# A change to a kernel

A Trainium2 kernel in raw Bass. Each change is traced through the code before it is run; then its result is given, and at the end why.

## The inputs

From the reference program:

~~~python
D_MODEL = 1024
BATCH = 1
SEQ = 256
DEPTH = 1
SB_HEADS = 8
SB_HEAD_DIM = 64
MLA_HEADS = 8
QK_NOPE_DIM = 64
QK_ROPE_DIM = 32
V_HEAD_DIM = 64
Q_LORA_RANK = 256
KV_LORA_RANK = 128
SB_WIDTH = SB_HEADS * SB_HEAD_DIM
MLA_WIDTH = MLA_HEADS * V_HEAD_DIM
D_MIX = SB_WIDTH + MLA_WIDTH
IN_COLS = 3 * SB_WIDTH + Q_LORA_RANK + KV_LORA_RANK + QK_ROPE_DIM
D_FF = 2816
CONV_WIDTH = 3
PLE_DIM = 256
Q_BLOCK = 128
ROPE_THETA = 10000.0
NORM_EPS = 1e-6
MAX_POS_OFFSET = 4096
CHUNK = 64
D_MIX_2 = D_MODEL
C_CONV = D_MIX_2 // 4
CONV_WIDTH_2 = 31
N_HEADS = 8
HEAD_DIM = 64
D_ATT = N_HEADS * HEAD_DIM
D_Q_LAT = 256
D_KV_LAT = 128
IDX_HEADS = 8
IDX_DIM = 64
TOPK_MAX = 256
C_POOL = D_MIX_2 // 4
POOL_WINDOWS = (2, 4, 8, 16)
POOL_GROUP = C_POOL // 4
N_GROUPS = 4
EXPERTS_PER_GROUP = 8
N_EXPERTS = N_GROUPS * EXPERTS_PER_GROUP
D_EXPERT = 512
MOE_BLOCK = 128
EPS = 1e-6
IN_SPLITS = (C_CONV, C_CONV, D_Q_LAT, D_KV_LAT, IDX_HEADS * IDX_DIM, IDX_DIM, IDX_HEADS, C_POOL)
def setup_inputs(seed=0):
    out = dict(first_inputs(seed))
    for name, value in second_inputs(seed + 1).items():
        if name != "x":
            out[name + "_2"] = value
    return out
def setup_inputs(seed=0):
    import zlib
    import numpy as np
    out = dict(_drawn_inputs(seed))
    spreads = {}
    factors = {'conv_b': 6.183,
     'g_ple_gate': 5.526,
     'b_ple_gate': 8.0,
     'norm1_g_2': 8.0,
     'conv_b_2': 52.749,
     'conv_ln_g_2': 8.0,
     'conv_ln_b_2': 50.986,
     'q_norm_g_2': 8.0,
     'kv_norm_g_2': 8.0,
     'w_uq_2': 3.159,
     'w_uk_2': 3.061,
     'pool_scale_2': 5.623,
     'norm2_g_2': 5.33,
     'router_g_b_2': 8.0,
     'router_e_b_2': 8.0}
    for name, (base, spread) in spreads.items():
        noise = np.random.default_rng([zlib.crc32(name.encode()), seed]).standard_normal(out[name].shape)
        drawn = base * np.exp(spread * noise) if base else spread * noise
        out[name] = __import__('jax').numpy.asarray(drawn.astype(out[name].dtype))
    for name, factor in factors.items():
        out[name] = (out[name] * factor).astype(out[name].dtype)
    return out
~~~

## The kernel

This version passes the check below. Parts that the changes do not touch are left out, as marked.

~~~python
import math
import concourse.bass as bass
from concourse import mybir
from contextlib import ExitStack
import numpy as np
F32 = mybir.dt.float32
F32R = mybir.dt.float32r
I32 = mybir.dt.int32
ALU = mybir.AluOpType
ACT = mybir.ActivationFunctionType
AX = mybir.AxisListType
S = 256
NE = 32
RING = 7
SLOT = 4096
EPS = 1e-6
BIG = 1e30
GONE = -3.4e38
OUTSIDE = -3.0e38
# ... lines 20 to 26 left out
NCOLS = 0
# ... lines 28 to 37 left out
class Queue:
    def __init__(self, sem, serial=False):
        self.sem, self.count, self.items, self.serial = sem, 0, [], serial
    def __call__(self, fn, *waits, inc=1):
        if self.serial and self.count:
            waits += ((self.sem, self.count),)
        waits = tuple(list(w) if isinstance(w, list) else w for w in waits)
        self.items.append((waits, fn, self.sem if inc else None, 1))
        self.count += 1 if inc else 0
        return (self.sem, self.count)
    def dma(self, fn, sem, value, *waits):
        self.items.append((waits, fn, sem, 16))
        return (sem, value)
    def emit(self, eng):
        seen = {}
        def wait(w):
# ... lines 54 to 59 left out
            sem, v = w
            if v > seen.get(id(sem), 0):
                eng.wait_ge(sem, v)
                seen[id(sem)] = v
        for waits, fn, sem, by in self.items:
            for w in waits:
                wait(w)
            ins = fn(eng)
            if sem is not None:
                ins.then_inc(sem, by)
def build(nc, A, out):
    with ExitStack() as ctx:
        def sb(name, shape, dt=F32):
            return ctx.enter_context(nc.sbuf_tensor(name, shape, dt))
        def sem(name):
            return ctx.enter_context(nc.semaphore(name))
        ring = sb("ring", [128, RING * SLOT])
        xT = sb("xT", [128, 2048])
        with nc.sbuf_tensor("fr_h", [128, 2048], F32R) as fr_h:
            pass
        hT = sb("hT", [128, 2048])
        sq = sb("sq", [128, 2048])
        yT = sb("yT", [128, 2048])
        with nc.sbuf_tensor("fr", [128, 17408], F32R) as fr:
            pass
        ar = sb("ar", [128, 17408])
# ... lines 86 to 88 left out
        rb = sb("rb", [128, 2, S])
        sd = sb("sd", [128, 2, S])
        misc = sb("misc", [128, 304])
        ps = ctx.enter_context(nc.psum_tensor("ps", [128, 8, 512], F32))
        pe, act, dve = (Queue(sem(f"s_{n}")) for n in ("pe", "act", "dve"))
        pool = Queue(sem("s_pool"), serial=True)
        sp = Queue(None)
        s_ring = [sem(f"s_ring{i}") for i in range(RING)]
        s_out = sem("s_out")
        def load(name, dst, src, *waits):
            return sp.dma(lambda e: e.dma_start(dst, src), sem(f"s_{name}"), 16, *waits)
        def col(name, k=0, n=1):
            o = COL[name][0] + k
            return cols[:, o:o + n]
# ... lines 103 to 105 left out
        def tile(buf, k, o=0):
            return buf[:, o + k * S:o + (k + 1) * S]
        def bank(b, lo=0, hi=512):
            return ps[:, b, lo:hi]
# ... lines 110 to 112 left out
        class Slot:
            def __init__(self, src, n, extra=None):
                if extra is not None:
                    name, places, waits = extra
                    self.i, self.parts, s_, lo = None, [], sem(f"s_{name}"), 0
                    for c, dst in enumerate(places):
                        hi = lo + dst.shape[1]
                        self.ready = sp.dma(lambda e, dst=dst, lo=lo, hi=hi: e.dma_start(dst, src[:, lo:hi]), s_, 16 * c + 16,
                                            waits)
                        self.parts.append((lo, hi, dst))
                        lo = hi
                    return
                i = turn[0] % RING
                turn[0] += 1
                self.i = i
                uses[i] += 1
                dst = self.mem = ring[:, i * SLOT:i * SLOT + n]
                self.ready = sp.dma(lambda e: e.dma_start(dst, src), s_ring[i], 16 * uses[i], freed[i])
            def ap(self, lo, n):
                if self.i is None:
                    for a, b, m in self.parts:
                        if a <= lo and lo + n <= b:
                            return m[:, lo - a:lo - a + n]
                return self.mem[:, lo:lo + n]
            def free(self, token):
                if self.i is not None:
                    freed[self.i] = token
        def stream(name, j, n=SLOT, extra=None):
            return Slot(A[name][j][:, 0:n], n, extra)
        read = [None] * 8
        nextb = [0]
        def take():
            b = nextb[0] % 8
            nextb[0] += 1
            return b
        def mm(o, l, r, start, stop, *waits, inc=0):
            return pe(lambda e: e.matmul(o, l, r, start=start, stop=stop, skip_group_check=True), *waits, inc=inc)
        def chain(o, pairs, *waits, first=True):
            n = len(pairs)
            for k, p in enumerate(pairs):
                t = mm(o, p[0], p[1], first and k == 0, k == n - 1, list(waits) if k == 0 else None,
                       p[2] if len(p) > 2 else None, inc=int(k == n - 1))
            return t
        def a_copy(o, i, *w, scale=1.0):
            return act(lambda e: e.activation(o, i, ACT.Copy, scale=scale), *w)
        def a_fn(o, i, f, *w, **kw):
            return act(lambda e: e.activation(o, i, f, **kw), *w)
        def v_copy(o, i, *w):
            return dve(lambda e: e.tensor_copy(o, i), *w)
        def v_tt(o, a, b, op, *w):
            return dve(lambda e: e.tensor_tensor(o, a, b, op), *w)
        def v_ts(o, a, s1, s2, op0, op1, *w):
            if op1 is None:
                return dve(lambda e: e.tensor_scalar(o, a, s1, None, op0), *w)
            return dve(lambda e: e.tensor_scalar(o, a, s1, s2, op0, op1), *w)
        def v_stt(o, a, s, b, op0, op1, *w):
            return dve(lambda e: e.scalar_tensor_tensor(out=o, in0=a, scalar=s, in1=b, op0=op0, op1=op1), *w)
        def p_tt(o, a, b, op, *w):
            return pool(lambda e: e.tensor_tensor(o, a, b, op), *w)
# ... lines 172 to 179 left out
        d_cols = load("cols", cols[:, 8:NCOLS], A["cols"][:, 8:NCOLS])
        d_con = load("con", con[:, :], A["con"])
        pos_i = ar[:, 15360:15360 + S].bitcast(I32)
        d_pos = load("pos", pos_i, A["pos"])
        ident, ntri, ones = cn("ident"), cn("ntri"), cn("ones")
        eps = misc[:, 0:1]
        t_eps = dve(lambda e: e.memset(misc[:, 0:1], EPS))
        def norm_scale(src, nt, dim, which, *waits, at=0, b=None):
            t = a_fn(sq[:, at:at + nt * S], src, ACT.Square, *waits)
            b = take() if b is None else b
            t = chain(bank(b, 0, S), [(ones, tile(sq, k, at)) for k in range(nt)], t, read[b], d_con)
            r = rb[:, which, :]
            t = a_fn(sd[:, which, :], bank(b, 0, S), ACT.Sqrt, t, t_eps, bias=eps, scale=1.0 / dim)
            read[b] = t
            return r, dve(lambda e: e.reciprocal(r, sd[:, which, :]), t)
        def apply_norm(dst, src, gain, nt, r, t_r, *waits, at=0):
            out_t = []
# ... lines 197 to 233 stand in the diff
        qn, kvn, cosT, sinT, rt = 12800, 13312, 13568, 13824, 14080
        cond, modp, pA, rxo = 15104, 6144, 16384, 17152
        oT = hT
        def wide(ap, n):
            return ap.rearrange("p (o t) -> p o t", o=1).broadcast_to([128, n, ap.shape[1]])
        def by(ap, n):
# ... lines 240 to 242 left out
        def spread_cond(*waits):
            c = ar[:, cond:cond + 256]
            t = pool(lambda e: e.memset(c, 0.0), *waits)
            t_cond.append(pool(lambda e: e.tensor_copy(by(c, 32)[:, :, 0], silu_c), t, t_silu))
# ... lines 247 to 251 left out
        th = []
# ... lines 253 to 256 left out
        def tiles_of(w, m, nt=8, ncol=512, width=128, src=None, toks=None, at=0):
            src, toks = (hT, th) if src is None else (src, toks)
            return [(w.ap(k * ncol + m, width), tile(src, k, at), toks[k]) for k in range(nt)]
# ... lines 260 to 268 left out
        for name, add, dst in (("sin", 0.0, sinT), ("cos", 0.25, cosT)):
# ... lines 270 to 317 left out
        read[1] = t_rc = v_ts(rcol, ps[:, 1, 0:2], 1.0 / 128, None, ALU.mult, None, t)
        def pair(buf, i, n=768):
            return ar[:, buf + (i % 2) * 768:buf + (i % 2) * 768 + n]
        def strict(ap, *w):
            v = ap.rearrange("p (h n) -> p h n", n=384)
            ts = []
# ... lines 324 to 377 left out
        mod = misc[:, 256:304]
        t_mod, part_of = [], {}
        def mod_slot(j):
            w = stream("modw", j)
            b = 4
            for k in range(8):
                q = 32 * (k % 4)
                t = mm(ps[q:q + 32, b, :], ar[:, cond + 32 * k:cond + 32 * k + 32], w.ap(k * 512, 512), k < 4, k >= 4,
                       w.ready, t_cond[-1], read[b], inc=int(k == 7))
            w.free(t)
            p = ar[:, modp + 512 * (j % 2):modp + 512 * (j % 2) + 512]
            read[b] = t = v_copy(p, bank(b), t, part_of.get(j - 2))
            part_of[j] = t
            if j not in (0, 8):
                mod_sum(j - 1)
        def mod_sum(j):
            p, mb = ar[:, modp + 512 * (j % 2):modp + 512 * (j % 2) + 512], 5
            for i in range(4):
                t = mm(ps[:, mb, i:i + 1], p[:, 128 * i:128 * i + 128], ones[:, 0:1], True, True,
                       part_of[j], read[mb], inc=int(i == 3))
            part_of[j] = t
            read[mb] = t = v_tt(mod[:, 4 * j:4 * j + 4], ps[:, mb, 0:4], col("mod_b", 4 * j, 4), ALU.add, t, d_cols)
            t_mod.append(t)
# ... lines 401 to 404 left out
        chain(bank(bq, 0, S), tiles_of(w, 0, ncol=448), w.ready, read[bq])
        t1 = chain(bank(bq, S, 512), tiles_of(w, 128, ncol=448))
        chain(bank(bk, 0, S), tiles_of(w, 256, ncol=448), read[bk])
# ... lines 408 to 410 left out
        read[bq] = t1 = v_tt(by(lat[:, 0:512], S), by(bank(bq), S), wide(rx0, 2), ALU.mult, t1, t_rx)
        read[bk] = tk = v_tt(lat[:, 512:768], bank(bk, 0, S), rx0, ALU.mult, t2)
# ... lines 413 to 416 left out
        read[bkr] = tb
# ... lines 418 to 433 left out
        r, t_r = norm_scale(lat[:, 0:512], 2, 256, 0, t1, b=4)
# ... lines 435 to 486 left out
        read[OB[1]] = a_copy(oT[:, 512:1024], bank(OB[1]), pv_done[3])
        t_osb.append(read[OB[1]])
        def softmax_heads(score_pair, mask_pair, scale, v, t_vv, bufs, small, fill=None):
# ... lines 490 to 492 left out
            def part1(i):
# ... lines 494 to 503 left out
                for par in range(2):
                    for lo, hi, c in ((0, 128, par), (128, 384, 2 + par)):
                        x = s[:, par * 384 + lo:par * 384 + hi]
                        te.append(a_fn(x, x, ACT.Exp, t3, bias=m[:, 4 + c:5 + c], scale=scale,
                                       accum_out=m[:, 8 + c:9 + c]))
# ... lines 509 to 551 left out
        small = misc[:, 16:48]
        tg = []
        def sb_group():
            r, t_r = norm_scale(oT[:, 0:1024], 4, 512, 0, t_osb, b=5)
            soft_tables()
            tg.extend(apply_norm(hT, hT, lambda k: col("g_grp", k), 4, r, t_r))
# ... lines 558 to 564 stand in the diff
                              ((yT[:, 0:768], yT[:, 768:1536]), (ar[:, pA:pA + 768], sq[:, 1280:2048])), small, mla_fill)):
# ... lines 566 to 618 stand in the diff
        def activate(j, bs, t):
            bufs = []
            for half in range(2):
                b, o, yu = bs[half], 1024 * (j % 2) + 512 * half, []
                for i in range(2):
                    f = 2 * j + i + 22 * half
                    y, u = yT[:, o + S * i:o + S * i + S], ps[:, b, S * i:S * i + S]
                    t1 = a_fn(y, u, ACT.Identity, t, conv_prev[j % 2], d_cols, scale=col("conv_w", 88 + f),
                              bias=col("conv_b", f))
# ... lines 628 to 642 left out
            yield
            t1 = split(g, fr[:, FH + 512 * j:FH + 512 * j + 512], fr[:, FL + 512 * j:FL + 512 * j + 512], p_tt, t1)
            conv_prev[j % 2] = t1
            t_f.extend([t1, t1])
        behind = None
        for j in range(11):
# ... lines 649 to 656 stand in the diff
                    mm(o, wh[:, c], xh, k == 0 and m % 2 == 0, False, t_w, tx[k], read[bs[m // 2]])
                    mm(o, wh[:, c], xl, False, False)
                    t = mm(o, wl[:, c], xh, False, k == 7, inc=int(m == 3))
                wp_free[i] = t
                if behind is not None and k >= 1:
# ... lines 662 to 747 stand in the diff
        rel, work, madd, p2, p4, p8, p16 = 8384, 9920, 10304, 10688, 11232, 11776, 12048
        pu, pmx, sA, wT, rwo, pwo, rbo, utri = 12320, 12864, 13376, 14912, 16448, 16736, 17244, 17280
        t_z = pool(lambda e: e.memset(ar[:, up:up + 576], 0.0), t_x)
# ... lines 751 to 763 stand in the diff
        read[0] = t_u = v_tt(upad[:, :, 30:286], by(bank(0), S), by(gate, S), ALU.mult, tg, t, t_z)
        acc = [ar[:, cacc + S * c:cacc + S * c + S] for c in range(2)]
        t_c = [v_ts(acc[0], upad[:, 0, 0:S], col("conv_k2", 0), col("conv_b2", 0), ALU.mult, ALU.add, t_u, d_cols)]
        for k in range(1, 31):
            t_c[0] = v_stt(acc[0], upad[:, 0, k:k + S], col("conv_k2", k), acc[0], ALU.mult, ALU.add, t_c[0])
        t_c.append(a_fn(acc[1], upad[:, 1, 0:S], ACT.Identity, t_u, d_cols, scale=col("conv_k2", 31), bias=col("conv_b2", 1)))
# ... lines 770 to 791 left out
        read[4] = t_ki = a_copy(ki[64:128, :], ps[0:64, 4, 0:S], t)
# ... lines 793 to 795 left out
        read[5] = t_wi = a_copy(wi, ps[:, 5, 0:16], t)
        t_sc = None
        t_relu = {}
        for i in range(4):
# ... lines 800 to 808 left out
            for par in range(2):
                h = 2 * i + par
                tn = []
                for lo, hi, c in ((0, 128, 0), (128, 384, 1)):
                    o = ar[:, score + lo:score + hi]
                    x = rl[:, par * 384 + lo:par * 384 + hi]
                    s_ = wi[:, 8 * c + h:8 * c + h + 1]
                    if h == 0:
                        tn.append(v_ts(o, x, s_, 0.0, ALU.mult, ALU.add, t, t_wi))
                    else:
                        tn.append(v_stt(o, x, s_, o, ALU.mult, ALU.add, t, t_sc))
# ... lines 820 to 840 stand in the diff
        w.free(t2)
        read[4] = t1 = a_copy(yT[:, 0:512], bank(4), t1)
        tq = a_fn(sq[:, 0:512], yT[:, 0:512], ACT.Square, t1)
        read[6] = tk = a_copy(yT[:, 512:768], bank(6, 0, S), t2)
        tk2 = a_fn(sq[:, 512:768], yT[:, 512:768], ACT.Square, tk)
        w_u = stream("win2", 3, 2048)
        for j in range(2):
            t = chain(bank(7, S * j, S * j + S), tiles_of(w_u, 128 * j, ncol=256), w_u.ready, read[7])
            if j == 0:
# ... lines 850 to 855 stand in the diff
        t_cq = []
        for k in range(2):
            t_cq.append(v_stt(tile(ar, k, cqn), tile(yT, k), col("q_norm", k), bank(5, 0, S), ALU.mult, ALU.mult, t, t1))
# ... lines 859 to 864 stand in the diff
        cvec = ar[:, cacc:cacc + 512]
        t_d = p_tt(by(cvec, S), by(cvec, S), wide(mu, 2), ALU.subtract, t)
        t_dq = a_fn(sq[:, 768:1280], cvec, ACT.Square, t_d)
        UQ, UK, UV, RW = 0, 1024, 2048, 2560
        w = stream("wsm2", 0, 3104)
        t_qu, t_qa = [], []
# ... lines 871 to 891 left out
        rw, pw = ar[:, rwo:rwo + 288], ar[:, pwo:pwo + 256]
        pool(lambda e, w=w: e.tensor_copy(rw, w.mem[:, RW:RW + 288]), w.ready)
        t_rw = pool(lambda e, w=w: e.tensor_copy(pw, w.mem[:, RW + 288:RW + 544]), w.ready)
        w.free([t, t_rw])
        t = over_rows(1, rc, t_rc, read[1])
        read[1] = t_dn = v_tt(by(cvec, S), by(cvec, S), wide(bank(1, 0, S), 2), ALU.mult, t, t_d)
# ... lines 898 to 919 stand in the diff
        t4 = p_tt(pview(p4, 2)[:, :, 16:272], pview(p2, 2)[:, :, 16:272], pview(p2, 2)[:, :, 14:270], ALU.add, t2)
        q4 = pview(p4, 2)[:, 1:2, :]
        t8 = p_tt(pview(p8, 1)[:, :, 16:272], q4[:, :, 16:272], q4[:, :, 12:268], ALU.add, t4)
        q8 = pview(p8, 1)
        t16 = p_tt(pview(p16, 1)[:, :, 16:272], q8[:, :, 16:272], q8[:, :, 8:264], ALU.add, t8)
        tpm = []
        for lo, src, c in ((0, p2, 0), (64, p4, 0), (0, p8, 1), (64, p16, 1)):
# ... lines 927 to 932 left out
        gc = misc[:, 48:56]
# ... lines 934 to 954 left out
        def wout2(i, ks, last=False):
# ... lines 956 to 992 left out
        tt, t_lg, sqd = [], None, []
# ... lines 994 to 1049 left out
        read[LG] = t
        gm, goh, t, t_gm = first_max(lg[:, :, 0:4], 4, t)
        dg = alloc(4)
        t_dg = v_tt(dg, lg[:, :, 0:4], bc(gm, 4), ALU.subtract, t_gm)
        t_dg = a_fn(dg, dg, ACT.Exp, t_dg)
# ... lines 1055 to 1095 left out
        t1 = dve(lambda e: e.tensor_reduce(gs[:, :, 0], dg, AX.X, ALU.add), t_dg)
# ... lines 1097 to 1100 left out
        t1 = v_stt(den, de, 1.0, gs, ALU.add, ALU.mult, t1, t2)
        t1 = dve(lambda e: e.reciprocal(den, den), t1)
        v_tt(oh2, oh2, bc(de, 8), ALU.mult, t2, t_oh2, t)
        gat = alloc(8)
        t2 = v_tt(gat, oh1, oh2, ALU.add, (dve.sem, dve.count))
# ... lines 1106 to 1111 left out
        read[rk] = t
# ... lines 1113 to 1167 left out
        for g in range(NE // 4):
# ... lines 1169 to 1172 left out
            for hbk in range(2):
                for s_ in range(4):
                    j = 12 * g + 4 * hbk + s_
                    w = stream("exps", j, extra=more.get(j))
                    for kk_ in range(2):
                        k = 2 * s_ + kk_
                        for q in range(4):
                            t = mm(ps[32 * q:32 * q + 32, hbk, :], sq[:, x0 + 128 * k + 32 * q:x0 + 128 * k + 32 * q + 32],
                                   w.ap(1024 * q + 512 * kk_, 512), k == 0, k == 7, w.ready, t_xg[g], read[hbk],
                                   inc=int(kk_ == 1 and q == 3))
                    w.free(t)
                if hbk == 0:
                    t_sl = a_fn(ar[:, sl:sl + 512], W1, ACT.Silu, t, t_av, p_w2)
                    read[0] = t_sl
# ... lines 1187 to 1194 stand in the diff
            for k in range(4):
                t = pe(lambda e, k=k: e.transpose(ps[:, 0, 128 * k:128 * k + 128], ar[:, av + 128 * k:av + 128 * k + 128], ident),
                       t_av, read[0], inc=int(k == 3))
            p_aT = t
            read[0] = t_aT = a_copy(ar[:, aT:aT + 512], bank(0), t, p_w2)
            for j in range(2):
                t = pe(lambda e, j=j, g=g: e.transpose(ps[:, 1, 128 * j:128 * j + 128], choice(SG, g)[:, j, :], ident),
# ... lines 1202 to 1225 left out
        others = [Queue(sem(f"o_{n}")) for n in ("pe", "act", "dve")]
        o_ring = [sem(f"o_ring{i}") for i in range(RING)]
        def overflow(pe, act, dve, sp):
# ... lines 1229 to 1235 left out
            def omm(o, l, r, start, stop, *waits, inc=0):
                return pe(lambda e: e.matmul(o, l, r, start=start, stop=stop, skip_group_check=True), *waits, inc=inc)
# ... lines 1238 to 1248 left out
            for n in range(4):
# ... lines 1250 to 1253 left out
                for c in range(4):
                    k = 4 * (n % 2) + c
                    o, x = hT[:, k * S + 128 * (n // 2):k * S + 128 * (n // 2) + 128], ps[:, n, 128 * c:128 * c + 128]
                    t_gT = rd[n] = act(lambda e, o=o, x=x, k=k: e.activation(o, x, ACT.Identity, scale=gc[:, k:k + 1],
                                                                          bias=sh[:, k:k + 1]), t)
            t_gr, t_gb, t_a2, t_sl = [None] * 2, [None] * 2, [None] * 2, [None] * 2
            for ex in range(NE):
# ... lines 1261 to 1282 left out
                for m in range(4):
# ... lines 1284 to 1288 left out
                    t1 = dve(lambda e, s2=s2, a_=a_, m=m, c=c: e.tensor_tensor(a_, s2, ps[:, 2 + m // 2, c:c + S], ALU.mult), t1, t_a2[p])
# ... lines 1290 to 1313 left out
        ends = [(q.sem, q.count) for q in (pe, act, dve, pool)]
# ... lines 1315 to 1322 left out
                with e.If_ne(reg, 0):
                    for s_, n in ends:
                        e.wait_ge(s_, n)
                    over.emit(e)
                    e.wait_ge(*t_end)
            mine.items.append(((), run, None, 0))
# ... lines 1329 to 1334 stand in the diff
                i = 2 * j + n
                t_sq[j, n] = a_fn(hT[:, 512 * i:512 * i + 512], bank(YB[i]), ACT.Square, t_sum[j, n], accum_out=part[:, i:i + 1])
        for j in range(2):
            t = v_tt(whole[:, j:j + 1], part[:, 2 * j:2 * j + 1], part[:, 2 * j + 1:2 * j + 2], ALU.add, t_sq[j, 0], t_sq[j, 1])
            t = a_fn(whole[:, 2 + j:3 + j], whole[:, j:j + 1], ACT.Sqrt, t, t_eps, bias=eps, scale=1.0 / 1024)
            r = whole[:, 4 + j:5 + j]
# ... lines 1341 to 1349 left out
        def _(e):
# ... lines 1351 to 1353 left out
        def _(e):
            pe.emit(e)
        @block.vector
        def _(e):
            dve.emit(e)
        @block.scalar
        def _(e):
            act.emit(e)
        @block.gpsimd
        def _(e):
# ... lines 1364 to 1375 left out
    return out
def lay_out(I):
    L = {k: np.asarray(v) for k, v in I.items()}
    for k in L:
        if L[k].ndim > 1 and L[k].shape[0] == 1 and k not in ("x", "p", "positions", "c_2"):
            L[k] = L[k][0]
# ... lines 1382 to 1387 stand in the diff
    parts = {
        "g_pre_mix": c128(L["g_pre_mix"]), "g_q_lat": c128(L["g_q_lat"]), "g_kv_lat": c128(L["g_kv_lat"]),
        "g_grp": np.concatenate([c128(L["g_grp_sb"]), c128(L["g_grp_mla"])], 1),
        "g_post_mix": c128(L["g_post_mix"]), "g_pre_ffn": c128(L["g_pre_ffn"]),
        "conv_w": np.concatenate([c128(L["conv_w"][i]) for i in range(3)], 1), "conv_b": c128(L["conv_b"]),
        "g_post_ffn": c128(L["g_post_ffn"]), "g_ple_gate": c128(L["g_ple_gate"]), "b_ple_gate": c128(L["b_ple_gate"]),
# ... lines 1394 to 1408 left out
        for half in range(2):
# ... lines 1410 to 1444 left out
    for g in range(4):
        lo = 64 * (g % 2)
# ... lines 1447 to 1451 left out
    for i, nm in enumerate(("exp_w1_2", "exp_w3_2")):
# ... lines 1453 to 1471 left out
~~~

## The check

Each version is built for the chip and then run in the instruction-level simulator with its race detector on. The run must end, and the outputs must be finite and agree with the reference within bounds. A version can fail by a data race, a semaphore race, a deadlock, NaN or inf, wrong values, a read of memory that it has not written, or a refusal by the build. The simulator fills memory that was never written with NaN and refuses most reads of bytes that still belong to an earlier tile.

## Change 1, to the kernel above

~~~diff
--- before.py
+++ after.py
@@ -197,37 +197,6 @@
             for k in range(nt):
                 out_t.append(v_stt(tile(dst, k, at), tile(src, k), gain(k), r, ALU.mult, ALU.mult, t_r, d_cols, *waits))
             return out_t
-        class Norm:
-            def __init__(self, which, b):
-                self.which, self.b, self.n, self.t = which, b, 0, None
-                a_fn(misc[:, 2:3], eps, ACT.Sqrt, t_eps)
-            def square(self, i, src, *waits):
-                return a_fn(sq[:, i * 512:(i + 1) * 512], src, ACT.Square, self.t if i == 0 else None, *waits)
-            def add(self, i, tok):
-                for n in range(2):
-                    k = 2 * i + n
-                    self.t = mm(bank(self.b, 0, S), ones, tile(sq, k), k == 0, k == 7, tok, read[self.b] if k == 0 else None,
-                                d_con, inc=int(n == 1))
-            def end(self):
-                r, d = rb[:, self.which, :], sd[:, self.which, :]
-                read[self.b] = t = a_fn(d, bank(self.b, 0, S), ACT.Sqrt, self.t, t_eps, bias=eps, scale=1.0 / 1024)
-                return r, dve(lambda e: e.reciprocal(r, d), t)
-        def residual(src_banks, gain, r, t_r, nb, fill=()):
-            nx = Norm(1, nb)
-            out, sqd = [], []
-            for i, b in enumerate(src_banks):
-                for n in range(2):
-                    t = v_stt(tile(yT, 2 * i + n), bank(b, n * S, n * S + S), gain(2 * i + n), r, ALU.mult, ALU.mult, t_r, d_cols)
-                read[b] = t
-                o, y = xT[:, i * 512:(i + 1) * 512], yT[:, i * 512:(i + 1) * 512]
-                t = p_tt(o, o, y, ALU.add, t)
-                out.append(t)
-                sqd.append(nx.square(i, o, t))
-            for j in fill:
-                mod_slot(j)
-            for i in range(4):
-                nx.add(i, sqd[i])
-            return out, nx.end()
         qT, kT, vS = 0, 1024, 2048
         sA, sB, wT = 3072, 4608, 6144
         qm, km, vm = 7680, 9728, 11776
@@ -558,7 +527,7 @@
         def mla_fill(i):
             if i == 1:
                 sb_group()
-            elif i < 6:
+            else:
                 mod_slot(i - (i > 1))
         t_om = []
         for j, t in enumerate(softmax_heads(mla_scores, mla_mask, 96 ** -0.5, vm, t_vm,
@@ -566,53 +535,115 @@
             o = oT[:, 1024 + 512 * j:1536 + 512 * j]
             read[OB[j]] = a_copy(o, bank(OB[j]), t)
             t_om.append(a_fn(sq[:, 512 * j:512 * j + 512], o, ACT.Square, read[OB[j]], tg))
+        def row_scale(b, nt, at, dim, c, *waits):
+            for j in range(2):
+                for k in range(nt):
+                    o = at + k * S + 128 * j
+                    t = mm(ps[:, b, j:j + 1], sq[:, o:o + 128], ones[:, 0:1], j == 0 and k == 0, k == nt - 1, *waits,
+                           inc=int(j == 1 and k == nt - 1))
+            return row_root(b, dim, c, t)
+        def row_root(b, dim, c, t):
+            m = misc[:, c:c + 4]
+            read[b] = t = a_fn(m[:, 0:2], ps[:, b, 0:2], ACT.Sqrt, t, t_eps, bias=eps, scale=1.0 / dim)
+            return m[:, 2:4], dve(lambda e: e.reciprocal(m[:, 2:4], m[:, 0:2]), t)
+        def over_rows(b, r, *waits):
+            for j in range(2):
+                t = mm(bank(b, 128 * j, 128 * j + 128), r[:, j:j + 1].broadcast_to([128, 128]), ident, True, True, *waits, inc=j)
+            return t
+        part, fac, mt, dg = misc[:, 56:60], misc[:, 72:78], yT, rb[:, 0, :]
+        def token_square(j, n, src, *waits):
+            i = 2 * j + n
+            return a_fn(sq[:, 512 * i:512 * i + 512], src, ACT.Square, *waits, accum_out=part[:, i:i + 1])
+        def token_diagonal(j, *waits):
+            t = v_tt(fac[:, j:j + 1], part[:, 2 * j:2 * j + 1], part[:, 2 * j + 1:2 * j + 2], ALU.add, *waits)
+            t = a_fn(fac[:, 2 + j:3 + j], fac[:, j:j + 1], ACT.Sqrt, t, t_eps, bias=eps, scale=1.0 / 1024)
+            t = dve(lambda e: e.reciprocal(fac[:, 4 + j:5 + j], fac[:, 2 + j:3 + j]), t)
+            return v_ts(dg[:, 128 * j:128 * j + 128], ident, fac[:, 4 + j:5 + j], None, ALU.mult, None, t, d_con)
+        def to_features(j, TB, *waits):
+            out = []
+            for k in range(8):
+                b = TB[k // 2]
+                o = (k % 2) * S + 128 * j
+                t = mm(bank(b, o, o + 128), mt[:, 1024 * j + 128 * k:1024 * j + 128 * k + 128], dg[:, 128 * j:128 * j + 128], True, True,
+                       read[b] if j == 0 else None, *waits, inc=k % 2)
+                out += [t] if k % 2 else []
+            return out
+        def add_turned(TB, gain, tt):
+            out = []
+            for k in range(8):
+                b, x = TB[k // 2], tile(xT, k)
+                t = v_stt(x, bank(b, (k % 2) * S, (k % 2) * S + S), gain(k), x, ALU.mult, ALU.add, tt[0][k // 2], tt[1][k // 2], d_cols)
+                read[b] = t
+                out.append(t)
+            return out
+        def x_square(i, tx_):
+            return a_fn(sq[:, i * 512:(i + 1) * 512], xT[:, i * 512:(i + 1) * 512], ACT.Square, tx_[2 * i + 1])
+        def x_sums(i, b, tok):
+            for k in (2 * i, 2 * i + 1):
+                for j in range(2):
+                    o = k * S + 128 * j
+                    t = mm(ps[:, b, j:j + 1], sq[:, o:o + 128], ones[:, 0:1], k == 0 and j == 0, k == 7, tok,
+                           read[b] if k == 0 and j == 0 else None, inc=int(k % 2 == 1 and j == 1))
+            return t
         w_o = [stream("wo", j) for j in range(2)]
-        nm = Norm(0, 7)
-        def wo_half(half, tok, i):
-            w = w_o[i // 2]
-            for n in range(2):
-                for k in range(4 * half, 4 * half + 4):
-                    t = mm(bank(i, n * S, n * S + S), w.ap(k * 512 + 256 * (i % 2) + 128 * n, 128), tile(hT, k),
-                           k == 0 and n == 0, k == 7, w.ready, tok[k], read[i], inc=int(n == 1 and k == 4 * half + 3))
+        def wo_part(j, n, ks):
+            for k in ks:
+                o = k * S + 128 * j
+                t = mm(bank(2 * j + n), hT[:, o:o + 128], w_o[n].ap(k * 512, 512), k == 0, k == 7, w_o[n].ready, tg[k],
+                       read[2 * j + n], inc=int(k == ks[-1]))
             return t
-        for i in range(4):
-            wo_half(0, tg, i)
-            if i == 0:
-                t = chain(bank(5, 0, S), [(ones, tile(sq, k), t_om[k // 2]) for k in range(4)], read[5])
-                read[5] = t = a_fn(sd[:, 1, :], bank(5, 0, S), ACT.Sqrt, t, t_eps, bias=eps, scale=1.0 / 512)
-                r = rb[:, 1, :]
-                t_r = dve(lambda e, r=r: e.reciprocal(r, sd[:, 1, :]), t)
-                for k in range(4, 8):
-                    tg.append(v_stt(tile(hT, k), tile(hT, k), col("g_grp", k), r, ALU.mult, ALU.mult, t_r, t_om))
-        banks, sqd = (0, 1, 2, 3), None
-        for i in range(4):
-            t = wo_half(1, tg, i)
-            w_o[i // 2].free(t)
-            if sqd is not None:
-                nm.add(i - 1, sqd)
-            sqd = nm.square(i, bank(i), t, tg)
-        nm.add(3, sqd)
-        r, t_r = nm.end()
-        nextb[0] = 0
-        t_x, (r, t_r) = residual(banks, lambda k: col("g_post_mix", k), r, t_r, 6, fill=(5, 6, 7))
-        mod_sum(7)
+        for n in range(2):
+            for j in range(2):
+                wo_part(j, n, range(4))
+                if (j, n) == (0, 0):
+                    t = chain(bank(5, 0, S), [(ones, tile(sq, k), t_om[k // 2]) for k in range(4)], read[5])
+                    read[5] = t = a_fn(sd[:, 1, :], bank(5, 0, S), ACT.Sqrt, t, t_eps, bias=eps, scale=1.0 / 512)
+                    r = rb[:, 1, :]
+                    t_r = dve(lambda e, r=r: e.reciprocal(r, sd[:, 1, :]), t)
+                    for k in range(4, 8):
+                        tg.append(v_stt(tile(hT, k), tile(hT, k), col("g_grp", k), r, ALU.mult, ALU.mult, t_r, t_om))
         XH, XL, FH, FL, WP = 0, 2048, 4096, 9728, 15360
         def split(src, hi, lo, low, *waits):
             t = a_copy(hi, src, *waits)
             return low(lo, src, hi.bitcast(F32), ALU.subtract, t)
-        wp_n, wp_free = [0], [None] * 4
+        wp_n, wp_free, t_oT = [0], [None] * 4, []
         def weight_parts(src, low, *waits):
             i = wp_n[0] % 4
             wp_n[0] += 1
             buf, o = (fr, WP + 1024 * i) if i < 2 else (fr_h, 1024 * (i - 2))
             h, l = buf[:, o:o + 512], buf[:, o + 512:o + 1024]
-            return i, h, l, split(src, h, l, low, wp_free[i], tx if i >= 2 else None, *waits)
-        tx = []
+            return i, h, l, split(src, h, l, low, wp_free[i], t_oT if i >= 2 else None, *waits)
         w_up = stream("wup", 0)
         ahead = [weight_parts(w_up.ap(512 * k, 512), p_tt, w_up.ready, t_om) for k in range(2)]
-        th = apply_norm(hT, xT, lambda k: col("g_pre_ffn", k), 8, r, t_r)
+        t_sq, t_mt, t_dg = {}, {}, {}
+        for n in range(2):
+            for j in range(2):
+                i = 2 * j + n
+                t = wo_part(j, n, range(4, 8))
+                t_mt[j, n] = v_copy(mt[:, 512 * i:512 * i + 512], bank(i), t)
+                t_sq[j, n] = token_square(j, n, bank(i), t)
+                read[i] = [t_mt[j, n], t_sq[j, n]]
+                if n:
+                    t_dg[j] = token_diagonal(j, t_sq[j, 0], t_sq[j, 1])
+            w_o[n].free(t)
+        t_oT.append(t)
+        ahead += [weight_parts(w_up.ap(512 * k, 512), p_tt, w_up.ready) for k in range(2, 4)]
+        TB = (6, 7, 0, 1)
+        tt = [to_features(j, TB, t_dg[j], t_mt[j, 0], t_mt[j, 1]) for j in range(2)]
+        t_x = add_turned(TB, lambda k: col("g_post_mix", k), tt)
+        sqd = [x_square(i, t_x) for i in range(4)]
+        mod_slot(6)
+        for i in range(4):
+            t = x_sums(i, 2, sqd[i])
+        r, t_r = row_root(2, 1024, 116, t)
+        t = over_rows(3, r, t_r, read[3])
+        mod_slot(7)
+        mod_sum(7)
+        tx = []
         for k in range(8):
-            tx.append(split(tile(hT, k), tile(fr, k, XH), tile(fr, k, XL), v_tt, th[k], tg))
+            th = v_stt(tile(yT, k), tile(xT, k), col("g_pre_ffn", k), bank(3, 0, S), ALU.mult, ALU.mult, t, tt)
+            tx.append(split(tile(yT, k), tile(fr, k, XH), tile(fr, k, XL), v_tt, th))
+        read[3] = th
         t_f = []
         FB = (0, 1, 4, 5)
         conv_prev = [None, None]
@@ -649,8 +680,8 @@
             w = stream("wup", j) if j else w_up
             bs = [FB[(2 * j + half) % 4] for half in range(2)]
             for k in range(8):
-                i, wh, wl, t_w = (ahead[k] if j == 0 and k < 2 else
-                                  weight_parts(w.ap(512 * k, 512), p_tt if k % 4 == 3 else v_tt, w.ready))
+                i, wh, wl, t_w = (ahead[k] if j == 0 and k < 4 else
+                                  weight_parts(w.ap(512 * k, 512), p_tt if k % 4 == 3 or (j == 0 and k % 2) else v_tt, w.ready))
                 for m in range(4):
                     o, c = bank(bs[m // 2], (m % 2) * S, (m % 2) * S + S), slice(128 * m, 128 * m + 128)
                     xh, xl = tile(fr, k, XH), tile(fr, k, XL)
@@ -662,86 +693,119 @@
                     next(behind, None)
             w.free(t)
             behind = activate(j, bs, t)
-        DB = (4, 5, 6, 7)
-        nm, sqd = Norm(0, 0), []
-        for j in range(6):
-            nk = 4 if j < 5 else 2
-            w = stream("wdown", j, nk * 1024)
-            for k in range(nk):
-                f = 4 * j + k
-                fh, fl = tile(fr, f, FH), tile(fr, f, FL)
-                for m in range(8):
-                    if m % 4 == 0:
-                        i, wh, wl, t_w = weight_parts(w.ap(k * 1024 + 128 * m, 512), p_tt if k == 3 and m else v_tt, w.ready)
-                    o, c = ps[:, DB[m // 2], (m % 2) * S:(m % 2) * S + S], slice(128 * (m % 4), 128 * (m % 4) + 128)
-                    mm(o, wh[:, c], fh, f == 0 and m % 2 == 0, False, t_w, t_f[f], read[DB[m // 2]])
-                    mm(o, wh[:, c], fl, False, False)
-                    t = mm(o, wl[:, c], fh, False, f == 21, inc=int(m % 4 == 3 or (f == 21 and m % 2 == 1)))
-                    if m % 4 == 3:
-                        wp_free[i] = t
-                        next(behind, None)
-                    if f == 21 and m % 2 == 1:
-                        sqd.append(nm.square(m // 2, bank(DB[m // 2]), t))
-            w.free(t)
+        t_up = t
+        DB = {(0, 0): 2, (0, 1): 3, (1, 0): 6, (1, 1): 7}
+        w_d = [stream("wdown", i, (4 if i < 5 else 2) * 1024) for i in range(6)]
+        pT, eT, brow = 0, 512, 2560
+        d_p = sp.dma(lambda e: e.dma_start(ar[:, pT:pT + 512], A["pT"]), sem("s_p"), 16, t_up)
+        d_b = sp.dma(lambda e: e.dma_start(ar[:, brow:brow + 1024], A["brow"]), sem("s_b"), 16, t_up)
+        def down_parts(f, n):
+            return weight_parts(w_d[f // 4].ap((f % 4) * 1024 + 512 * n, 512), p_tt if f % 4 == 3 and n else v_tt, w_d[f // 4].ready)
+        def down(f, j, n, wh, wl, t_w):
+            fh, fl = (fr[:, o + S * f + 128 * j:o + S * f + 128 * j + 128] for o in (FH, FL))
+            o = bank(DB[j, n])
+            mm(o, fh, wh, f == 0, False, t_w, t_f[f], read[DB[j, n]])
+            mm(o, fh, wl, False, False)
+            return mm(o, fl, wh, False, f == 21, inc=1)
+        t_sq, t_mt, t_dg = {}, {}, {}
+        def down_out(j, n, t):
+            b, i = DB[j, n], 2 * j + n
+            t_mt[j, n] = v_copy(mt[:, 512 * i:512 * i + 512], bank(b), t, conv_prev)
+            t_sq[j, n] = token_square(j, n, bank(b), t)
+            read[b] = [t_mt[j, n], t_sq[j, n]]
+            if n:
+                t_dg[j] = token_diagonal(j, t_sq[j, 0], t_sq[j, 1])
+        for f in range(20):
+            for n in range(2):
+                i, wh, wl, t_w = down_parts(f, n)
+                for j in range(2):
+                    t = down(f, j, n, wh, wl, t_w)
+                wp_free[i] = t
+                next(behind, None)
+            if f % 4 == 3:
+                w_d[f // 4].free(t)
+            if f == 8:
+                a_fn(misc[:, 2:3], eps, ACT.Sqrt, t_eps)
+        for n in range(2):
+            wps = [down_parts(f, n) for f in (20, 21)]
+            for j in range(2):
+                for f, (i, wh, wl, t_w) in zip((20, 21), wps):
+                    wp_free[i] = t = down(f, j, n, wh, wl, t_w)
+                down_out(j, n, t)
+        w_d[5].free(t)
+        t_down = t
+        spread_cond(t)
+        w_p = stream("wple", 0, 2048)
+        t_e = {}
+        def embed(j, n):
+            b = 4 + j
+            t = chain(bank(b), [(ar[:, pT + k * S + 128 * j:pT + k * S + 128 * j + 128], w_p.ap(k * 1024 + 512 * n, 512))
+                                for k in range(2)], w_p.ready, d_p, read[b])
+            o = eT + 1024 * j + 512 * n
+            read[b] = t_e[j, n] = a_copy(ar[:, o:o + 512], bank(b), t)
+            return t
+        embed(0, 0)
+        TB = (0, 1, 2, 3)
+        tt = [to_features(j, TB, t_dg[j], t_mt[j, 0], t_mt[j, 1]) for j in range(2)]
+        t_x = add_turned(TB, lambda k: col("g_post_ffn", k), tt)
+        th = [a_fn(tile(hT, k), tile(xT, k), ACT.Copy, t_x[k], t_down, scale=col("g_ple_gate", k)) for k in range(8)]
+        embed(1, 0)
+        embed(0, 1)
+        w_p.free(embed(1, 1))
+        sqd = [x_square(i, t_x) for i in range(4)]
+        mod_slot(8)
+        ZB = {(0, 0): 6, (1, 0): 7, (0, 1): 0, (1, 1): 1}
+        t_gz, t_sq, t_dg = {}, {}, {}
+        w = stream("wgate", 0)
+        for k in range(8):
+            for j in range(2):
+                o = k * S + 128 * j
+                t_gz[j, 0] = mm(bank(ZB[j, 0]), hT[:, o:o + 128], w.ap(k * 512, 512), k == 0, k == 7, w.ready, th[k],
+                               read[ZB[j, 0]], inc=int(k == 7))
+            if k == 3:
+                for i in range(4):
+                    t = x_sums(i, 3, sqd[i])
+                r3, t_r3 = row_root(3, 1024, 120, t)
+        w.free(t_gz[1, 0])
+        w = stream("wgate", 1)
+        for j in range(2):
+            for k in range(8):
+                o = k * S + 128 * j
+                t = mm(bank(ZB[j, 1]), hT[:, o:o + 128], w.ap(k * 512, 512), k == 0, k == 7, w.ready, read[ZB[j, 1]], inc=int(k == 7))
+            t_gz[j, 1] = t
+        w.free(t)
+        for n in range(2):
+            for j in range(2):
+                b, i = ZB[j, n], 2 * j + n
+                y, g = mt[:, 512 * i:512 * i + 512], ar[:, eT + 512 * i:eT + 512 * i + 512]
+                read[b] = t = v_stt(y, bank(b), r3[:, j:j + 1], ar[:, brow + 512 * n:brow + 512 * n + 512], ALU.mult, ALU.add,
+                                    t_gz[j, n], t_r3, d_b, tt)
+                t = a_fn(y, y, ACT.Sigmoid, t)
+                if n and j:
+                    a_fn(misc[:, 2:3], eps, ACT.Sqrt, t_eps)
+                t_mt[j, n] = v_tt(y, y, g, ALU.mult, t, t_e[j, n])
+                t_sq[j, n] = token_square(j, n, y, t_mt[j, n])
+                if n:
+                    t_dg[j] = token_diagonal(j, t_sq[j, 0], t_sq[j, 1])
+        mod_slot(9)
+        TB = (2, 3, 6, 7)
+        tt = [to_features(j, TB, t_dg[j], t_mt[j, 0], t_mt[j, 1]) for j in range(2)]
+        t_x = add_turned(TB, lambda k: col("g_post_ple", k), tt)
+        sqd = [x_square(i, t_x) for i in range(4)]
+        mod_slot(10)
         for i in range(4):
-            nm.add(i, sqd[i])
-        r, t_r = nm.end()
-        spread_cond(t)
-        t_x, (r, t_r) = residual(DB, lambda k: col("g_post_ffn", k), r, t_r, 1, fill=(8, 9, 10, 11))
-        mod_sum(11)
-        th = apply_norm(hT, xT, lambda k: col("g_ple_gate", k), 8, r, t_r)
-        pT, eT = 0, 512
-        d_p = sp.dma(lambda e: e.dma_start(ar[:, pT:pT + 512], A["pT"]), sem("s_p"), 16, t)
-        w = stream("wple", 0, 2048)
-        nextb[0] = 0
-        t_e = []
-        for i in range(4):
-            b = take()
-            for n in range(2):
-                t = chain(bank(b, n * S, n * S + S), [(w.ap(k * 1024 + 256 * i + 128 * n, 128), tile(ar, k, pT)) for k in range(2)],
-                          w.ready, d_p, read[b])
-            read[b] = a_copy(ar[:, eT + 512 * i:eT + 512 * i + 512], bank(b), t)
-            t_e.append(read[b])
-        w.free(t)
-        nm = Norm(0, 5)
-        banks, ts, sqd, tts = [], [], None, []
-        for j in range(2):
-            w = stream("wgate", j)
-            for i in range(2):
-                b = take() % 4
-                chain(bank(b, 0, S), tiles_of(w, 256 * i), w.ready, read[b])
-                t = chain(bank(b, S, 512), tiles_of(w, 256 * i + 128))
-                c = 2 * j + i
-                for n in range(2):
-                    t1 = a_fn(tile(yT, 2 * c + n), bank(b, n * S, n * S + S), ACT.Sigmoid, t, bias=col("b_ple_gate", 2 * c + n))
-                read[b] = t1
-                y = yT[:, 512 * c:512 * c + 512]
-                t1 = v_tt(y, y, ar[:, eT + 512 * c:eT + 512 * c + 512], ALU.mult, t1, t_e[c])
-                tts.append(t1)
-                if sqd is not None:
-                    nm.add(c - 1, sqd)
-                sqd = nm.square(c, y, t1)
-            w.free(t)
-        nm.add(3, sqd)
-        r, t_r = nm.end()
-        nx, t_x = Norm(1, 6), []
-        for i in range(4):
-            for n in range(2):
-                k = 2 * i + n
-                t = v_stt(tile(yT, k), tile(yT, k), col("g_post_ple", k), r, ALU.mult, ALU.mult, t_r, tts)
-            o, y = xT[:, i * 512:(i + 1) * 512], yT[:, i * 512:(i + 1) * 512]
-            t = p_tt(o, o, y, ALU.add, t)
-            t_x.append(t)
-            nx.add(i, nx.square(i, o, t))
-        r_x = nx.end()
-        def modulated(part_scale, part_shift, gain, r_x):
+            t = x_sums(i, 2, sqd[i])
+        r, t_r = row_root(2, 1024, 124, t)
+        t_over = over_rows(3, r, t_r, read[3])
+        mod_slot(11)
+        def modulated(part_scale, part_shift, gain):
             gc = misc[:, 64:72]
             t_g = v_stt(gc, mod[:, 8 * part_scale:8 * part_scale + 8], 1.0, col(gain, 0, 8), ALU.add, ALU.mult, t_mod)
-            r, t_r = r_x
-            th = apply_norm(hT, xT, lambda k: gc[:, k:k + 1], 8, r, t_r, t_g)
             o = []
             for k in range(8):
-                o.append(v_ts(tile(hT, k), tile(hT, k), mod[:, 8 * part_shift + k:8 * part_shift + k + 1], None, ALU.add, None, th[k]))
+                t = v_stt(tile(hT, k), tile(xT, k), gc[:, k:k + 1], bank(3, 0, S), ALU.mult, ALU.mult, t_over, t_g, t_gz[1, 1])
+                o.append(a_fn(tile(hT, k), tile(hT, k), ACT.Identity, t, bias=mod[:, 8 * part_shift + k:8 * part_shift + k + 1]))
+            read[3] = t
             return o
         up, cacc, ctmp, qi, kiT, wiT = 0, 576, 1088, 1600, 2624, 2880
         cqn, ckvn, qu, qabs, vd, score = 3136, 3648, 3904, 4928, 6976, 8000
@@ -751,13 +815,15 @@
         t_z3 = pool(lambda e: e.memset(ar[:, p2:pu + 544], 0.0), t_x)
         ut = ar[:, utri:utri + 128]
         t_ut = p_tt(ut, ones, ntri, ALU.add, t_x)
-        th = modulated(1, 0, "norm1_g", r_x)
+        th = modulated(1, 0, "norm1_g")
         w = stream("win2", 0)
-        chain(bank(0, 0, S), tiles_of(w, 0), w.ready, read[0])
-        chain(bank(0, S, 512), tiles_of(w, 128))
-        chain(bank(1, 0, S), tiles_of(w, 256), read[1])
-        t = chain(bank(1, S, 512), tiles_of(w, 384))
+        for k in range(8):
+            for m in range(4):
+                b = m // 2
+                t = mm(bank(b, (m % 2) * S, (m % 2) * S + S), w.ap(512 * k + 128 * m, 128), tile(hT, k), k == 0 and m % 2 == 0, k == 7,
+                       w.ready, th[k], read[b], inc=int(k == 7 and m == 3))
         w.free(t)
+        mod_sum(11)
         gate = ar[:, ctmp:ctmp + 512]
         read[1] = tg = a_fn(gate, bank(1), ACT.Sigmoid, t, t_x)
         upad = ar[:, up:up + 572].rearrange("p (c t) -> p c t", t=286)
@@ -820,21 +886,22 @@
                 t_sc = tn
             t_relu[i] = t_sc
         taps(29, 31)
-        def row_scale(b, nt, at, dim, c, *waits):
-            for j in range(2):
-                for k in range(nt):
-                    o = at + k * S + 128 * j
-                    t = mm(ps[:, b, j:j + 1], sq[:, o:o + 128], ones[:, 0:1], j == 0 and k == 0, k == nt - 1, *waits,
-                           inc=int(j == 1 and k == nt - 1))
-            return row_root(b, dim, c, t)
-        def row_root(b, dim, c, t):
-            m = misc[:, c:c + 4]
-            read[b] = t = a_fn(m[:, 0:2], ps[:, b, 0:2], ACT.Sqrt, t, t_eps, bias=eps, scale=1.0 / dim)
-            return m[:, 2:4], dve(lambda e: e.reciprocal(m[:, 2:4], m[:, 0:2]), t)
-        def over_rows(b, r, *waits):
-            for j in range(2):
-                t = mm(bank(b, 128 * j, 128 * j + 128), r[:, j:j + 1].broadcast_to([128, 128]), ident, True, True, *waits, inc=j)
-            return t
+        sc = ar[:, score:score + 384]
+        far = ar[0:64, score:score + 384].rearrange("p (c t) -> p c t", t=64)[:, 1:6:4, :]
+        t = dve(lambda e: e.memset(far, OUTSIDE), t_sc)
+        wk = ar[:, work:work + 384]
+        t = v_copy(wk, sc, t)
+        tw = [t, t]
+        m8 = misc[:, 96:112]
+        def top_rounds(n):
+            for _ in range(n):
+                for c, (lo, hi) in enumerate(((0, 128), (128, 384))):
+                    x, m = wk[:, lo:hi], m8[:, 8 * c:8 * c + 8]
+                    tw[c] = dve(lambda e, x=x, m=m: e.max(m, x), tw[c])
+                for c, (lo, hi) in enumerate(((0, 128), (128, 384))):
+                    x, m = wk[:, lo:hi], m8[:, 8 * c:8 * c + 8]
+                    tw[c] = dve(lambda e, x=x, m=m: e.match_replace(x, m, x, GONE), tw[c])
+        top_rounds(4)
         for j in range(2):
             t1 = chain(bank(4, S * j, S * j + S), tiles_of(w, 128 + 128 * j), read[4])
         t2 = chain(bank(6, 0, S), tiles_of(w, 384), read[6])
@@ -850,6 +917,7 @@
                 rq, t_rq = row_scale(5, 2, 0, 256, 116, tq, read[5])
                 rk_, t_rk = row_scale(0, 1, 512, 128, 120, tk2, read[0])
         w_u.free(t)
+        top_rounds(3)
         puv = ar[:, pu:pu + 544].rearrange("p (c t) -> p c t", t=272)
         read[7] = t_pu = a_copy(puv[:, :, 16:272], by(bank(7), S), t, t_z3)
         t = over_rows(5, rq, t_rq, read[5])
@@ -859,6 +927,9 @@
         read[5] = t_cq[-1]
         t = over_rows(0, rk_, t_rk, read[0])
         read[0] = t_ckv = v_stt(ar[:, ckvn:ckvn + S], yT[:, 512:768], col("kv_norm"), bank(0, 0, S), ALU.mult, ALU.mult, t, tk)
+        top_rounds(1)
+        ma = ar[:, madd:madd + 384]
+        t_ma = v_ts(ma, wk, -3.3e38, -BIG, ALU.is_ge, ALU.mult, tw)
         t_mu = chain(bank(1, 0, S), [(ones, tile(ar, k, cacc)) for k in range(2)], t_c, read[1])
         mu = rb[:, 0, :]
         read[1] = t = a_copy(mu, bank(1, 0, S), t_mu, scale=1.0 / 256)
@@ -898,22 +969,6 @@
         t_mix = []
         for c in range(2):
             t_mix.append(a_fn(tile(yT, c), acc[c], ACT.Silu, t_dn, t_cq, scale=col("ln_g", c), bias=col("ln_b", c)))
-        sc = ar[:, score:score + 384]
-        far = ar[0:64, score:score + 384].rearrange("p (c t) -> p c t", t=64)[:, 1:6:4, :]
-        t = dve(lambda e: e.memset(far, OUTSIDE), t_sc)
-        wk = ar[:, work:work + 384]
-        t = v_copy(wk, sc, t)
-        tw = [t, t]
-        m8 = misc[:, 96:112]
-        for rnd in range(8):
-            for c, (lo, hi) in enumerate(((0, 128), (128, 384))):
-                x, m = wk[:, lo:hi], m8[:, 8 * c:8 * c + 8]
-                tw[c] = dve(lambda e, x=x, m=m: e.max(m, x), tw[c])
-            for c, (lo, hi) in enumerate(((0, 128), (128, 384))):
-                x, m = wk[:, lo:hi], m8[:, 8 * c:8 * c + 8]
-                tw[c] = dve(lambda e, x=x, m=m: e.match_replace(x, m, x, GONE), tw[c])
-        ma = ar[:, madd:madd + 384]
-        t_ma = v_ts(ma, wk, -3.3e38, -BIG, ALU.is_ge, ALU.mult, tw)
         def pview(o, c):
             return ar[:, o:o + 272 * c].rearrange("p (c t) -> p c t", t=272)
         t2 = p_tt(pview(p2, 2)[:, :, 16:272], puv[:, :, 16:272], puv[:, :, 15:271], ALU.add, t_pu)
@@ -1187,8 +1242,6 @@
             t_used[g] = t
             if g == 0:
                 over_tokens()
-            if g == NE // 4 - 1:
-                a_fn(misc[:, 2:3], eps, ACT.Sqrt)
             read[1] = t_av = v_tt(ar[:, av:av + 512], ar[:, sl:sl + 512], W2_, ALU.mult, t, t_sl, p_aT)
             if g + 1 < NE // 4:
                 gather(g + 1)
@@ -1329,6 +1382,7 @@
         for mine, over in ((pe, o_pe), (act, o_act), (dve, o_dve), (sp, o_sp)):
             branch(mine, over)
         part, whole = misc[:, 116:120], misc[:, 120:126]
+        act(lambda e: e.preload_act_table_set("sqrt_and_others"), inc=0)
         t_sq = {}
         for n in range(2):
             for j in range(2):
@@ -1382,6 +1436,7 @@
     A = {}
     A["xT"] = _feat(L["x"][0])
     A["pT"] = _feat(L["p"][0, 0])
+    A["brow"] = np.ascontiguousarray(np.broadcast_to(L["b_ple_gate"].reshape(1, 1024), (128, 1024)))
     A["pos"] = np.ascontiguousarray(np.broadcast_to(L["positions"].astype(np.int32).reshape(1, S), (128, S)))
     def c128(v):
         return v.reshape(-1, 128).T
~~~

### Trace

1. Hunks, in order.
   - 197: removes `Norm` and `residual`.
   - 558: `mla_fill` loses its `i < 6` bound.
   - 566: moves `row_scale`, `row_root` and `over_rows` up. Adds token-major helpers over `part` (misc 56:60), `fac` (72:78), `mt` (yT) and `dg` (rb half 0). `wo` is rebuilt on banks 0-3, turned into 6,7,0,1; sums go to bank 2 and the broadcast to bank 3. Four weight parts are prepared ahead.
   - 649: splits of those parts go partly to Pool.
   - 662: `wdown` token-major in banks 2,3,6,7; six slots streamed at once; `pT`, `brow` and `eT` in ar 0:3584; gate in 6,7,0,1; `modulated` reads bank 3.
   - 751: `win2` loop with k outermost, and `mod_sum(11)` moved.
   - 820, 850, 859, 898: top-k rounds moved earlier.
   - 1187, 1329: table preload moved. 1382: `brow` input.

2. Does anything printed still need the removed names? In `build`, only removed lines use `nm`, `Norm` and `residual`. Among the waits removed with them are those on `self.t` and on the Pool add into `xT`; the `xT` add is now on DVE. Left-out lines cannot be searched.

3. `mla_fill`: i=6 now gives `mod_slot(5)`, so a later `mod_slot(6)` finds `part_of[5]` for `mod_sum(5)`. The loop that calls `fill` is left out. A call at i=7 would only recompute slot 6 with the same values.

4. Are the layouts right? For `wo`, out(j,n) = hT[:, k*S+128j].T @ `w_o[n].ap(k*512, 512)`; the old column for i was 512*(i//2)+256*(i%2)+128n, so n is the old i//2. `wdown` uses (f%4)*1024+512n, the same columns as 128*m. At f=20 and f=21 the offsets are 0 and 1024 in a 2048-wide slot. `to_features` gives mt.T @ diag, which is feature-major and scaled per token. `eT+1024j+512n` equals `eT+512*i` with i=2j+n. `brow` holds b along the free axis for every token. The values agree.

5. Do the accumulation flags hold? `x_sums` starts only at k=0, j=0, and column 1 then meets cleared bits and overwrites. In `win2`, m=0 and m=2 start at k=0 while m=1 and m=3 overwrite in the bank just cleared. `down` has one 512-column group per bank. In `to_features` nothing accumulates. This closes with the zero-region rule in the Trainium skill's "PSUM — Partial Sum Buffer".

6. Weight-part buffers: `ahead` takes i=0,1 at fr 15360:17408 (waiting `t_om`) and i=2,3 in `fr_h`, the bytes of hT. The latter wait `t_oT`, appended by `t_oT.append(t)` before the call, with t the last `wo_part`. `Queue.__call__` copies the list then, so the token is present. For f=20,21 the two parts of n=0 and the two of n=1 use four distinct buffers, and `wp_free` is set inside the j loop. After `down`, hT is rewritten with `t_down`.

7. Ring slots: six `wdown` streams come after every `wup` slot is freed, so six of seven slots are occupied. `wple` is streamed after `w_d[5].free(t)`. SP sends `d_p` and `d_b` after waiting `t_up`; the PE order leading to `t_up` does not need them. No cycle appears. `t_f[20]` needs the last generator to have run; forty `next(behind, None)` calls precede f=20, against seven per trip after the first in the up loop.

8. Reused scratch. `dg` is rewritten by DVE after PE read it: the second `token_diagonal` waits `t_sq`, which waited a `down` matmul later on PE than `to_features`. PE matmuls complete in program order. `mt` is rewritten with `conv_prev` in `down_out` and with `tt` in the gate. `sq` in the gate's `token_square` follows `t_mt`, which followed `t_r3`, so the `x_sums` reads are finished.

9. Who reads a PSUM bank, and when? In the `wo` loop at n=0, j=0, i=0: `t = wo_part(0, 0, range(4, 8))`, then `t_mt[j, n] = v_copy(mt[:, 512 * i:512 * i + 512], bank(i), t)` on DVE and `t_sq[j, n] = token_square(j, n, bank(i), t)` on ACT. Both read bank 0, partitions 0-127, columns 0:512. Both wait only t, a PE token. `token_square` passes `*waits` straight to `a_fn`, so no edge joins DVE and ACT. `read[i] = [t_mt[j, n], t_sq[j, n]]` guards only the next writer.

10. Could another wait order that pair by accident? Before the first `token_square`, ACT holds the two `ahead` copies, waiting `w_up.ready`, `t_om` and `wp_free`; none comes from the `v_copy`. DVE's earlier work does not wait the square either. At the last trip (1,1), bank 3, the pair again has only t. `down_out` repeats it in banks 2, 3, 6 and 7: the copy additionally waits `conv_prev`, and the square does not wait the copy.

11. Is a read against a read harmless? "PSUM — Partial Sum Buffer" says ScalarE-read with VectorE-read on one bank and quadrant raises the collision, and that readers then mostly get wrong data. The removed code read in turn: `nx.square` took SBUF, and the banks' `v_stt` followed the squares through `nm.end()`. The other printed code evacuates first, for example `a_copy(yT[:, 0:512], bank(4), t1)` and then Square from yT. The new pair is therefore an unordered two-engine access to one bank.

12. Remaining hunks, operands. `add_turned` and the gate's `v_stt` each have one PSUM input. `th` uses `ACT.Copy` with a column as scale; the Trainium skill lists scale as an immediate or a per-partition pointer operand, and nothing against it for Copy. No printed line shows the builder's check.

13. Remaining hunks, order. `modulated` writes hT after `t_gz[1, 1]`, the last gate matmul. It needs mod columns 0:16, filled by `mod_sum(0..3)`, so `mod_sum(11)` may come later. That sum reads ar 6656:7168 before `qabs` and `vd` overwrite those bytes, provided the left-out writes follow PE tokens. The top-k rounds keep `tw[c]` chains and wait `t_sc`. `preload_act_table_set` has `inc=0`, so no count moves; its definition is not printed.

14. Weighing: values, slots, flags and scratch hold wherever lines are printed. The one fault found is the DVE copy and ACT square on the same bank after the same PE token, at eight places, first in bank 0 of the `wo` output. The two instructions become ready together, so overlap is likely. The doubt is whether the detector counts two reads as a bank conflict. The forecast is a bank conflict reported at the `wo` evacuation; failing that, a pass.

Verdict before the run: it fails with a data race (chance of passing: 46 in 100).

### Result

The version failed with a data race.

~~~text
PsumBankConflict: PSUM bank conflict (core 0): Activation READ(ps) and the earlier DVE READ(ps) both use PSUM bank 0, partitions 0-31, and nothing orders them: the earlier instruction is DVE instruction #120 and engine Activation is only synchronized with DVE instructions through #119.
Prior Instruction I-8925 : DVE TensorCopy wait:S[s_pe]>=98 out=[dt.float32@yT_set:[[2048, 128], [1, 512]]] in=[dt.float32@ps_set:[[4096, 128], [1, 512]]]  update:S[s_dve]++1
Current Instruction I-10704 : ACT Activation wait:S[s_pe]>=98 out=[dt.float32@sq_set:[[2048, 128], [1, 512]], dt.float32@misc_set+56:[[304, 128], [1, 1]]] in=[dt.float32@ps_set:[[4096, 128], [1, 512]], 0, 1, 0] func=ActivationFunctionType.Square  update:S[s_act]++1
~~~

## Trying a fix

Step 9 found this fault: I-8925 is the DVE `v_copy` and I-10704 the ACT `token_square` of bank 0, both waiting only `s_pe` >= 98. This repair orders each square after its copy, in the `wo` loop and in `down_out`.

~~~diff
--- before.py
+++ after.py
@@ -622,5 +622,5 @@
                 t = wo_part(j, n, range(4, 8))
                 t_mt[j, n] = v_copy(mt[:, 512 * i:512 * i + 512], bank(i), t)
-                t_sq[j, n] = token_square(j, n, bank(i), t)
+                t_sq[j, n] = token_square(j, n, bank(i), t, t_mt[j, n])
                 read[i] = [t_mt[j, n], t_sq[j, n]]
                 if n:
@@ -712,5 +712,5 @@
             b, i = DB[j, n], 2 * j + n
             t_mt[j, n] = v_copy(mt[:, 512 * i:512 * i + 512], bank(b), t, conv_prev)
-            t_sq[j, n] = token_square(j, n, bank(b), t)
+            t_sq[j, n] = token_square(j, n, bank(b), t, t_mt[j, n])
             read[b] = [t_mt[j, n], t_sq[j, n]]
             if n:
~~~

Every one of the eight squares now waits for the DVE copy of its own bank, and `read` still holds the next writer back until both are done. No count moves and each new wait names an instruction queued earlier, so no cycle arises. The run stopped at the first `wo` evacuation, so a later race or wrong value in the many moved scratch areas may still show; the printed orders checked make a pass the likelier result. Chance of passing: 80 in 100.

The patched version passed the check.

The patched version passed, so ordering each square after its DVE copy cures the conflict. The waits rule out overlap between the copy and the square of the same bank, at all eight places; the token-major layout and the other hunks stay. No hunk was tested alone, and the patched version was not run on a chip. No other printed place needs mending.

## Why change 1 failed

The deciding rule, from the message and the Trainium skill's "PSUM — Partial Sum Buffer", is that two engines may not access one bank and quadrant together, reads included. In the earlier kernel the square read the bank first; the DVE reads came in `residual`, behind `nm.end()`.

On a chip the run would go wrong whenever the reads overlap: that page reports the error on 20/20 executes for ScalarE read with VectorE read, mostly with wrong data. This kernel on a chip: not run.

The trace in hindsight. One sentence of step 11 is too broad: "The other printed code evacuates first" does not fit the closing loop, where `a_fn(hT[:, 512 * i:512 * i + 512], bank(YB[i]), ACT.Square, t_sum[j, n], accum_out=part[:, i:i + 1])` squares straight from a bank; the forecast did not rest on it. Step 1 also misplaces hunk 649: the four parts prepared ahead are all subtracted through `p_tt` where `ahead` is built, and the hunk's new term `(j == 0 and k % 2)` moves only the later part at j=0, k=5 to Pool. Steps 9 to 11 decided the case, and they hold on the two reads and the missing edge. The count of eight places holds, four in the `wo` loop and four through `down_out`.

The result settles step 14's doubt whether two reads count as a conflict. The patched version keeps the `ACT.Copy` with a column scale and `preload_act_table_set`, so step 12's builder doubt and step 13's unprinted definition did not stop the check.

Step 3 (a call at i=7), step 2 (uses in unprinted lines) and step 13 (left-out writes of `qabs` and `vd`) rested on left-out lines; the patched version leaves those places as they were.

To carry over. When a change makes ScalarE and VectorE both access the same 32-partition quadrant of one PSUM bank, reads included, check that some chain of waits orders one access after the other. A list in `read[b]` orders only the next writer.
